# A change to a kernel

A Trainium2 kernel in Tile. Each change is traced through the code before it is run; then its result is given, and at the end why.

## The inputs

From the reference program:

~~~python
D_MODEL = 1024
BATCH = 1
SEQ = 512
DEPTH = 1
MEM_LEN = 256
HG_HEADS = 4
HG_KEY_DIM = 128
HG_VAL_DIM = 128
HG_CHUNK = 64
HG_QK = HG_HEADS * HG_KEY_DIM
HG_V = HG_HEADS * HG_VAL_DIM
SB_HEADS = 8
SB_HEAD_DIM = 64
SB_W = SB_HEADS * SB_HEAD_DIM
SB_BLOCK = 128
XA_HEADS = 4
XA_HEAD_DIM = D_MODEL // XA_HEADS
XA_W = XA_HEADS * XA_HEAD_DIM
N_GROUPS = 4
EXPERTS_PER_GROUP = 4
N_EXPERTS = N_GROUPS * EXPERTS_PER_GROUP
TOP_K_INNER = 2
EXPERT_FF = 512
IN_SPLITS = (HG_QK, HG_QK, HG_V, HG_V, SB_W, SB_W, SB_W, D_MODEL, D_MODEL)
N_IN = HG_QK * 2 + HG_V * 2 + SB_W * 3 + D_MODEL * 2
LN_EPS = 1e-5
RMS_EPS = 1e-6
DN_ALPHA = (2 * DEPTH) ** 0.25
DN_BETA = (8 * DEPTH) ** -0.25
kernel_name = "hybrid_hgrn2_stickbreaking_hmoe_deepnorm"
_drawn_inputs = setup_inputs
def setup_inputs(seed: int = 0) -> dict:
    key = jax.random.key(seed)
    ks = jax.random.split(key, 32)
    f32 = jnp.float32
    def nrm(k, shape, scale):
        return jax.random.normal(k, shape, f32) * scale
    def gain(k, shape):
        return jnp.ones(shape, f32) + 0.02 * jax.random.normal(k, shape, f32)
    return {
        "x": nrm(ks[0], (BATCH, SEQ, D_MODEL), 1.0),
        "mem": nrm(ks[1], (BATCH, MEM_LEN, D_MODEL), 1.0),
        "ln_in_g": gain(ks[2], (D_MODEL,)),
        "ln_in_b": nrm(ks[3], (D_MODEL,), 0.02),
        "w_in": nrm(ks[4], (DEPTH, D_MODEL, N_IN), D_MODEL ** -0.5),
        "hg_lb_logits": nrm(ks[5], (DEPTH + 1, HG_QK), 0.1),
        "hg_norm_g": gain(ks[6], (DEPTH, HG_VAL_DIM)),
        "w_branch_a": nrm(ks[7], (DEPTH, HG_V, D_MODEL), HG_V ** -0.5 * DN_BETA),
        "w_branch_b": nrm(ks[8], (DEPTH, SB_W, D_MODEL), SB_W ** -0.5 * DN_BETA),
        "w_mix_out": nrm(ks[9], (DEPTH, D_MODEL, D_MODEL), D_MODEL ** -0.5 * DN_BETA),
        "ln1_g": gain(ks[10], (DEPTH, D_MODEL)),
        "ln1_b": nrm(ks[11], (DEPTH, D_MODEL), 0.02),
        "xa_wq": nrm(ks[12], (DEPTH, D_MODEL, XA_W), D_MODEL ** -0.5),
        "xa_wk": nrm(ks[13], (DEPTH, D_MODEL, XA_W), D_MODEL ** -0.5),
        "xa_wv": nrm(ks[14], (DEPTH, D_MODEL, XA_W), D_MODEL ** -0.5 * DN_BETA),
        "xa_wo": nrm(ks[15], (DEPTH, XA_W, D_MODEL), XA_W ** -0.5 * DN_BETA),
        "ln2_g": gain(ks[16], (DEPTH, D_MODEL)),
        "ln2_b": nrm(ks[17], (DEPTH, D_MODEL), 0.02),
        "router_wg": nrm(ks[18], (DEPTH, D_MODEL, N_GROUPS), D_MODEL ** -0.5),
        "router_bg": nrm(ks[19], (DEPTH, N_GROUPS), 0.01),
        "router_we": nrm(ks[20], (DEPTH, D_MODEL, N_EXPERTS), D_MODEL ** -0.5),
        "router_be": nrm(ks[21], (DEPTH, N_EXPERTS), 0.01),
        "moe_w1": nrm(ks[22], (DEPTH, N_EXPERTS, D_MODEL, EXPERT_FF), D_MODEL ** -0.5),
        "moe_w3": nrm(ks[23], (DEPTH, N_EXPERTS, D_MODEL, EXPERT_FF), D_MODEL ** -0.5),
        "moe_w2": nrm(ks[24], (DEPTH, N_EXPERTS, EXPERT_FF, D_MODEL), EXPERT_FF ** -0.5 * DN_BETA),
        "ln3_g": gain(ks[25], (DEPTH, D_MODEL)),
        "ln3_b": nrm(ks[26], (DEPTH, D_MODEL), 0.02),
    }
def setup_inputs(seed=0):
    import zlib
    import numpy as np
    out = dict(_drawn_inputs(seed))
    spreads = {}
    factors = {'hg_lb_logits': 4.735,
     'hg_norm_g': 27.669,
     'router_bg': 22.019,
     'router_be': 34.094,
     'ln3_g': 21.811,
     'ln3_b': 21.869}
    for name, (base, spread) in spreads.items():
        noise = np.random.default_rng([zlib.crc32(name.encode()), seed]).standard_normal(out[name].shape)
        drawn = base * np.exp(spread * noise) if base else spread * noise
        out[name] = __import__('jax').numpy.asarray(drawn.astype(out[name].dtype))
    for name, factor in factors.items():
        out[name] = (out[name] * factor).astype(out[name].dtype)
    return out
~~~

## The kernel

This version passes the check below. Parts that the changes do not touch are left out, as marked.

~~~python
from contextlib import ExitStack
import concourse.bass as bass
import concourse.tile as tile
from concourse import mybir
from concourse._compat import with_exitstack
F32 = mybir.dt.float32
F32R = mybir.dt.float32r
BF = mybir.dt.bfloat16
I8 = mybir.dt.int8
I32 = mybir.dt.int32
AF = mybir.ActivationFunctionType
ALU = mybir.AluOpType
AX = mybir.AxisListType
P = 128
T = 512
NT = 4
D = 1024
ALPHA = 2.0 ** 0.25
class Weights:
    def __init__(self, nc, ahead):
        self.nc, self.ahead = nc, ahead
        self.src, self.raw_free, self.raw, self.parts = [], [], {}, {}
        self.out_free, self.placed, self.own = [], {}, {}
        self.loaded = self.split = 0
    def add(self, ap):
        self.src.append(ap)
        return len(self.src) - 1
    def buffers(self, raw=(), out=()):
        self.raw_free += raw
        self.out_free += out
        self.load()
    def load(self):
        while self.raw_free and self.loaded < len(self.src):
            ap, buf = self.src[self.loaded], self.raw_free.pop(0)
            self.nc.sync.dma_start(buf.rearrange("p (k n) -> p k n", n=ap.shape[-1]), ap)
            self.raw[self.loaded] = buf
            self.loaded += 1
# ... lines 38 to 54 left out
    def get(self, j):
        self.prepare(j + self.ahead)
        return self.parts[j]
    def done(self, j):
        del self.parts[j]
        if j in self.own:
            self.out_free.append(self.own.pop(j))
@with_exitstack
def tile_kernel(ctx, tc, x, mem, ln_in_g, ln_in_b, w_in, hg_lb_logits, hg_norm_g, w_branch_a, w_branch_b,
# ... lines 64 to 68 left out
    pp = ctx.enter_context(tc.tile_pool(name="pp", bufs=1))
    ps = ctx.enter_context(tc.tile_pool(name="ps", bufs=4, space=bass.MemoryType.PSUM))
    def tap(name, ap):
        if dbg and name in dbg:
            nc.sync.dma_start(dbg[name], ap)
# ... lines 74 to 76 left out
    W = Weights(nc, 2)
    def block(w, c0, nk):
        return [W.add(w[2 * q * P:(2 * q + 2) * P, c0:c0 + 512].rearrange("(k p) n -> p k n", p=P))
                for q in range(nk // 2)]
# ... lines 81 to 97 left out
    def acc():
        return ps.tile([P, 512], F32, tag="acc", name=nc.get_next_instruction_name() + "_acc")
    def msp():
        return ps.tile([P, 512], F32, tag="ms", name=nc.get_next_instruction_name() + "_ms")
    def slot(i, shape, dt=F32, name=None):
        return pp.tile(shape, dt, tag=f"slot{i}", name=name)
    def work(name, shape, dt=F32, bufs=2):
        return pp.tile(shape, dt, tag=name, bufs=bufs, name=nc.get_next_instruction_name() + name)
    xres = pp.tile([P, NT, D], F32, name="xres")
# ... lines 107 to 111 left out
    ones = pp.tile([1, P], F32, name="ones")
    nc.vector.memset(ones, 1.0)
    gb_in = pp.tile([P, 2, D], F32, tag="gb", name="gb_in")
    for i in range(4):
        a = ps.tile([P, 512], F32, tag="acc", name=f"gbacc{i}")
        nc.tensor.matmul(a, ones, gb_row.rearrange("p a d -> p (a d)")[:, i * 512:(i + 1) * 512], start=True, stop=True)
        nc.scalar.copy(gb_in[:, i // 2, (i % 2) * 512:(i % 2 + 1) * 512], a)
    def row_bcast(ap, n):
        return bass.AP(tensor=ap.tensor, offset=ap.offset, ap=[[0, P], [1, n]])
    def load_gb(g, b):
        t = pp.tile([P, 2, D], F32, tag="gb", name=nc.get_next_instruction_name() + "gb")
        nc.gpsimd.dma_start(t[:, 0], row_bcast(g, D))
        nc.gpsimd.dma_start(t[:, 1], row_bcast(b, D))
        return t[:, 0], t[:, 1]
    raws = pp.tile([P, 4, 1024], F32, name="raws")
    outs = pp.tile([P, 4, 2, 1024], F32R, name="outs")
# ... lines 128 to 130 left out
    ident = pp.tile([P, P], F32, name="ident")
    nc.gpsimd.memset(ident, 1.0)
    nc.gpsimd.affine_select(ident, ident, pattern=[[-1, P]], compare_op=ALU.is_equal, fill=0.0, base=0,
                            channel_multiplier=1)
    mhalf = pp.tile([P, 16], F32, name="mhalf")
    nc.gpsimd.memset(mhalf, -0.5)
    lbl = pp.tile([P, 2, 4], F32, name="lbl")
    for r in range(2):
        nc.gpsimd.dma_start(lbl[:, r], hg_lb_logits[r].rearrange("(h p) -> p h", p=P))
    normg = pp.tile([P, P], F32, name="normg")
    nc.gpsimd.dma_start(normg, row_bcast(hg_norm_g, P))
    masks = pp.tile([P, 7, 64], I8, name="masks")
# ... lines 143 to 147 left out
        nc.gpsimd.affine_select(mk, mk, pattern=[[-2 * m, nb], [0, m]], compare_op=ALU.is_ge, fill=0.0, base=0,
                                channel_multiplier=1)
        nc.gpsimd.affine_select(mk, mk, pattern=[[2 * m, nb], [0, m]], compare_op=ALU.is_gt, fill=0.0, base=m,
                                channel_multiplier=-1)
    def mm3(o, lh, ll, rh, rl, start, stop):
        nc.tensor.matmul(o, lh, rh, start=start, stop=False)
        nc.tensor.matmul(o, lh, rl, start=False, stop=False)
        nc.tensor.matmul(o, ll, rh, start=False, stop=stop)
    def split(hi, lo, src):
        nc.scalar.copy(hi, src)
        nc.vector.tensor_tensor(lo, src, hi.bitcast(F32), op=ALU.subtract)
    side = []
    def tick(n=1.0):
        for s in list(side):
            s[1] -= n
            while s[1] <= 0:
                try:
                    s[1] += next(s[0]) or 1
                except StopIteration:
                    side.remove(s)
                    break
    def begin(gen, wait=0):
        side.append([gen, wait])
    def finish(gen=None):
        while side:
            tick()
    def rsqrt(o, v):
        nc.gpsimd.tensor_tensor(o, v, mhalf[:, :v.shape[-1]], op=ALU.pow)
    def layer_norm(xt, gb):
        st = work("bnst", [P, 2, 6])
        for i in range(2):
            nc.vector.bn_stats(st[:, i], xt[:, i * 512:(i + 1) * 512])
        mv = work("bnmv", [P, 4])
        nc.vector.bn_aggr(mv[:, 0:2], st.rearrange("p a b -> p (a b)"))
        nc.vector.tensor_scalar(mv[:, 2:3], mv[:, 1:2], 1e-5, None, op0=ALU.add)
        rsqrt(mv[:, 3:4], mv[:, 2:3])
        nc.vector.scalar_tensor_tensor(xt, xt, mv[:, 0:1], gb[0], op0=ALU.subtract, op1=ALU.mult)
        nc.vector.scalar_tensor_tensor(xt, xt, mv[:, 3:4], gb[1], op0=ALU.mult, op1=ALU.add)
    def transposed(xt, hi, lo, t, nk=8):
        for q in range(nk // 4):
            p = msp()
            for i in range(4):
                nc.tensor.transpose(p[:, i * P:(i + 1) * P], xt[:, (4 * q + i) * P:(4 * q + i + 1) * P], ident)
            pv = p.rearrange("p (k n) -> p k n", n=P)
            split(hi[q][:, :, t * P:(t + 1) * P], lo[q][:, :, t * P:(t + 1) * P], pv)
    def piece(a, qi, qn, w, xh, xl, nk=2):
        for kk in range(nk):
            k = nk * qi + kk
            mm3(a, xh(k), xl(k), w[0][:, kk], w[1][:, kk], k == 0, k == nk * qn - 1)
    def natural(qs, xh, xl, evac, tiles=range(NT)):
        accs = [acc() for t in tiles]
        for qi, j in enumerate(qs):
            w = W.get(j)
            for t, a in zip(tiles, accs):
                piece(a, qi, len(qs), w, lambda k: xh(k, t), lambda k: xl(k, t))
                if j == qs[-1]:
                    evac(t, a)
                tick()
            W.done(j)
    def natural_major(qss, xh, xl, evac, before=None):
# ... lines 208 to 233 left out
    hTl = [slot(i + 2, [P, 4, T], F32R, name=f"hTl{i}") for i in (0, 1)]
    def cols(ts):
        return lambda k, t: ts[k // 4][:, k % 4, t * P:(t + 1) * P]
    def rows(ts):
        return lambda k: ts[k // 4][:, k % 4]
    V = slot(4, [P, NT, 512], name="hgV")
    def start_tile(t):
        transposed(xres[:, t], hTh, hTl, t)
        if t + 1 < NT:
            layer_norm(xres[:, t + 1], (gb_in[:, 0], gb_in[:, 1]))
# ... lines 244 to 247 left out
    lb = pp.tile([P, 8], F32, name="lb")
    lbm = pp.tile([P, 4], F32, name="lbm")
# ... lines 250 to 256 left out
    FF = slot(5, [P, 4, T], name="hgF")
    K = slot(7, [P, 4, T], name="hgK")
    Q = slot(8, [P, 4, T], name="hgQ")
    ST = slot(9, [P, 4, 4, P], name="hgST")
    def ev_f(h, a):
        sg = work("w2k", [P, T], bufs=7)
        nc.scalar.activation(sg, a, AF.Sigmoid)
        nc.vector.tensor_scalar(FF[:, h], sg, lb[:, 4 + h:5 + h], lb[:, h:h + 1], op0=ALU.mult, op1=ALU.add)
        nc.vector.tensor_scalar(K[:, h], FF[:, h], -1.0, 1.0, op0=ALU.mult, op1=ALU.add)
# ... lines 266 to 275 left out
    G = slot(10, [P, NT, 512], name="hgG")
    oTa_h = oTa_l = None
    def hgrn():
# ... lines 279 to 311 left out
        tc_ = pp.tile([P, 16], F32, name="tchunk")
# ... lines 313 to 316 left out
        S = None
        for c in range(4):
# ... lines 319 to 332 left out
            if c < 3:
# ... lines 334 to 345 left out
                S = S2
# ... lines 347 to 360 left out
    QS = slot(11, [P, 4, T], name="sbQ")
    KS = slot(12, [P, 4, T], name="sbK")
    VS = slot(13, [P, NT, 512], name="sbV")
    def ev_g(t, a):
        sg = work("w2k", [P, T], bufs=7)
        nc.scalar.activation(sg, a, AF.Sigmoid)
        nc.vector.tensor_tensor(sg, a, sg, op=ALU.mult)
        nc.vector.tensor_tensor(G[:, t].rearrange("p (h v) -> p h v", v=P), sg.rearrange("p (h v) -> p h v", v=P),
                                normg[:, None, :].to_broadcast([P, 4, P]), op=ALU.mult)
# ... lines 370 to 373 left out
    Y = [pp.tile([P, 4, T], F32, tag="gb", name="ya0"), None]
# ... lines 375 to 404 left out
        def turn(pr, e, b):
            if b == 0:
                AT[pr, e] = slot((4, 7)[e], [P, 4, T], name=f"sbAT{pr}{e}")
            be = wts.pop((pr, e, b))
            n = (b + 1) * P
            tp = msp()
            for j in range(b + 1):
                nc.tensor.transpose(tp[:, j * P:(j + 1) * P], be[:, j * P:(j + 1) * P], ident)
            nc.scalar.copy(AT[pr, e][:, :b + 1, b * P:n], tp[:, :n].rearrange("p (j n) -> p j n", n=P))
        def values(pr, e):
            h = 2 * pr + e
            es = slice(64 * e, 64 * e + 64)
            if e == 0:
                o[pr] = msp()
            for j in range(4):
                nc.tensor.matmul(o[pr][es, j * P:], VS[:, j, h * 64:(h + 1) * 64], AT[pr, e][:, j, j * P:],
                                 start=j == 0, stop=j == 3)
            if e == 1:
                split(oTb_h[:, pr], oTb_l[:, pr], o[pr])
# ... lines 424 to 435 left out
    for cb in range(2):
        trans(q_ba[cb], lambda k: oTa_h[:, k], lambda k: oTa_l[:, k],
              lambda m, a: nc.vector.tensor_tensor(Y[cb][:, m], Y[cb][:, m], a, op=ALU.mult))
    gt = [slot(5 + cb, [P, 4, T], name=f"gateb{cb}") for cb in range(2)]
    for cb in range(2):
        trans(q_gb[cb], rows(hTh), rows(hTl), lambda m, a: nc.scalar.activation(gt[cb][:, m], a, AF.Sigmoid))
    finish()
    tap("ma0", Y[0])
# ... lines 444 to 448 left out
    for cb in range(2):
        def ev_b(m, a):
            g = gt[cb][:, m]
            nc.vector.tensor_tensor(g, g, a, op=ALU.mult)
            nc.vector.tensor_tensor(g, g, Y[cb][:, m], op=ALU.add)
            split(mTh[cb][:, m], mTl[cb][:, m], g)
        trans(q_bb[cb], lambda k: oTb_h[:, k], lambda k: oTb_l[:, k], ev_b)
    tap("m", mTh[0].bitcast(F32))
    gb1 = load_gb(ln1_g, ln1_b)
    def residual(cb):
        def ev(t, a):
            s = xres[:, t, cb * 512:(cb + 1) * 512]
            nc.vector.scalar_tensor_tensor(s, s, ALPHA, a, op0=ALU.mult, op1=ALU.add)
        return ev
    meTh = slot(9, [P, 8, 256], F32R, name="meTh")
    meTl = slot(10, [P, 8, 256], F32R, name="meTl")
    def mem_side():
        yield 4
        for t in range(2):
            transposed(memt[:, t], [meTh[:, 0:4], meTh[:, 4:8]], [meTl[:, 0:4], meTl[:, 4:8]], t)
            yield 2
    begin(mem_side())
    natural(q_mix[0], cols(mTh), cols(mTl), residual(0))
    finish()
    def ev_mix1(c, t, a):
        residual(1)(t, a)
        layer_norm(xres[:, t], gb1)
# ... lines 476 to 483 left out
    def x1_side():
        yield 8
        for t in range(NT):
            transposed(xres[:, t], x1h, x1l, t)
            yield 4
    begin(x1_side())
    for cb in range(2):
        trans(q_k[cb], lambda k: meTh[:, k], lambda k: meTl[:, k],
              lambda m, a: split(KXh[:, 4 * cb + m], KXl[:, 4 * cb + m], a), n=256)
    def project_v(cb):
        cs = slice(cb * 512, (cb + 1) * 512)
        natural(q_v[cb], lambda k, t: meTh[:, k, t * P:(t + 1) * P], lambda k, t: meTl[:, k, t * P:(t + 1) * P],
                lambda t, a: split(VXh[:, t, cs], VXl[:, t, cs], a), tiles=range(2))
    project_v(0)
    finish()
    gb2 = load_gb(ln2_g, ln2_b)
    qT, oX = {}, {}
    def project_q(hp):
        for i in range(2):
            qT[2 * hp + i] = slot(((4, 7), (11, 12))[hp][i], [P, 2, 2, T], F32R, name=f"qX{hp}{i}")
        def ev_q(m, a):
            t = qT[2 * hp + m // 2]
            split(t[:, 0, m % 2], t[:, 1, m % 2], a)
        trans(q_xq[hp], rows(x1h), rows(x1l), ev_q)
    PT = {}
    def scores(h):
        pt = [msp(), msp()]
        for tp in range(2):
            s = msp()
            for u in range(2):
                t = 2 * tp + u
                for kk in range(2):
                    mm3(s[:, u * 256:(u + 1) * 256], qT[h][:, 0, kk, t * P:(t + 1) * P],
                        qT[h][:, 1, kk, t * P:(t + 1) * P], KXh[:, 2 * h + kk], KXl[:, 2 * h + kk], kk == 0, kk == 1)
            mx = work("xamx", [P, 8], bufs=4)
            nc.vector.tensor_reduce(mx[:, 0:2], s.rearrange("p (u m) -> p u m", u=2), op=ALU.max, axis=AX.X)
            nc.vector.tensor_scalar(mx[:, 2:4], mx[:, 0:2], -1.0 / 16, None, op0=ALU.mult)
            ex = work("w2k", [P, 512], bufs=7)
            for u in range(2):
                us = slice(u * 256, (u + 1) * 256)
                nc.scalar.activation(ex[:, us], s[:, us], AF.Exp, bias=mx[:, 2 + u:3 + u], scale=1.0 / 16,
                                     accum_out=mx[:, 4 + u:5 + u])
            nc.vector.reciprocal(mx[:, 6:8], mx[:, 4:6])
            for u in range(2):
                us = slice(u * 256, (u + 1) * 256)
                nc.vector.tensor_scalar(ex[:, us], ex[:, us], mx[:, 6 + u:7 + u], None, op0=ALU.mult)
            yield 3
            for u in range(2):
                t = 2 * tp + u
                for mc in range(2):
                    nc.tensor.transpose(pt[mc][:, t * P:(t + 1) * P], ex[:, u * 256 + mc * P:u * 256 + (mc + 1) * P],
                                        ident)
        PT[h] = []
        for mc in range(2):
# ... lines 538 to 540 left out
            PT[h].append((hi, lo))
        yield 2
    def attend(h):
        oX[h] = slot((4, 7, 11, 12)[h], [P, 2, 2, T], F32R, name=f"oX{h}")
        for vc in range(2):
            o = msp()
            c0 = h * 256 + vc * P
            for mc in range(2):
                mm3(o, VXh[:, mc, c0:c0 + P], VXl[:, mc, c0:c0 + P], *PT[h][mc], mc == 0, mc == 1)
            split(oX[h][:, 0, vc], oX[h][:, 1, vc], o)
            yield 1
    def cross(heads):
        for h in heads:
            yield from scores(h)
            yield from attend(h)
    project_q(0)
    begin(cross((0, 1)))
    project_q(1)
    finish()
    def cross2():
        yield from scores(2)
        yield from scores(3)
    begin(cross2())
    for i, j in enumerate(q_wo[0]):
        w = slot(i, [P, 2, 1024], F32R, name=f"wo{i}")
        W.placed[j] = (w[:, 0], w[:, 1])
# ... lines 567 to 572 left out
    def oc(part):
        return lambda k, t: oX[k // 2][:, part, k % 2, t * P:(t + 1) * P]
    m13 = slot(13, [P, 2 * D], name="m13")
    used = [0]
    def take(shape, dt=F32):
        n = 1
        for d in shape:
            n *= d
        w = n if dt != BF else n // 2
        t = m13[:, used[0]:used[0] + w]
        used[0] += w
        t = t if dt == F32 else t.bitcast(dt)
        names = "abc"[:len(shape)]
        if len(shape) == 1:
            return t
        return t.rearrange(f"p ({' '.join(names)}) -> p {' '.join(names)}", **{n: d for n, d in zip(names, shape)})
    wr = take([8, 20], F32)
    nc.gpsimd.dma_start(wr[:, :, 0:4], router_wg[0].rearrange("(k p) n -> p k n", p=P))
    nc.gpsimd.dma_start(wr[:, :, 4:20], router_we[0].rearrange("(k p) n -> p k n", p=P))
    rbias = take([20], F32)
    nc.gpsimd.dma_start(rbias[:, 0:4], row_bcast(router_bg, 4))
    nc.gpsimd.dma_start(rbias[:, 4:20], row_bcast(router_be, 16))
    w4 = take([4], F32)
    nc.gpsimd.iota(w4, pattern=[[-1, 4]], base=4, channel_multiplier=0, allow_small_or_imprecise_dtypes=True)
    off_row = take([1], F32)
    nc.gpsimd.iota(off_row, pattern=[[0, 1]], base=0, channel_multiplier=1, allow_small_or_imprecise_dtypes=True)
    slots_b = take([P], BF)
    nc.gpsimd.iota(slots_b, pattern=[[1, P]], base=0, channel_multiplier=0, allow_small_or_imprecise_dtypes=True)
    ones_b = take([P], BF)
    nc.gpsimd.memset(ones_b, 1.0)
    tri_b = take([P], BF)
    nc.gpsimd.memset(tri_b, 1.0)
    nc.gpsimd.affine_select(tri_b, tri_b, pattern=[[1, P]], compare_op=ALU.is_gt, fill=0.0, base=0,
                            channel_multiplier=-1)
    cols_b = take([NT, 16, 8], BF)
    nc.gpsimd.iota(cols_b[:, :, :, 0], pattern=[[0, NT], [0, 16]], base=0, channel_multiplier=1,
                   allow_small_or_imprecise_dtypes=True)
    nc.gpsimd.iota(cols_b[:, :, :, 1], pattern=[[P, NT], [0, 16]], base=0, channel_multiplier=0,
                   allow_small_or_imprecise_dtypes=True)
    nc.gpsimd.memset(cols_b[:, :, :, 2], -4096.0)
    nc.gpsimd.memset(cols_b[:, :, :, 7], 0.0)
    W.buffers([s[:, i] for s in [slot(i, [P, 2, D], name=f"ring{i}") for i in (5, 6, 9)] for i in range(2)])
    x2T = slot(10, [P, 2, 8, P], name="x2T")
    x2d = tc.dram_tile([T, D], F32, name="x2d")
    yd = tc.dram_tile([2 * T, D], F32, name="yd")
    NE = 16
    M12 = take([NT, 2, NE], F32)
    Mb = take([NT, NE], BF)
    pm = take([NT, NE], F32)
    rt = {}
    def route_in(t):
        nc.gpsimd.dma_start(x2d[t * P:(t + 1) * P], xres[:, t])
        for q in range(2):
            p = msp()
            for i in range(4):
                nc.tensor.transpose(p[:, i * P:(i + 1) * P], xres[:, t, (4 * q + i) * P:(4 * q + i + 1) * P], ident)
            nc.scalar.copy(x2T[:, t % 2, 4 * q:4 * q + 4].rearrange("p k n -> p (k n)"), p)
    rtp = {}
    def route_scores(t):
        p = rtp[t] = msp()
        for k in range(8):
            nc.tensor.matmul(p[:, 0:20], x2T[:, t % 2, k], wr[:, k], start=k == 0, stop=k == 7)
    def first_max(oh, v, mx, tmp, m2):
        n = v.shape[1]
        nc.vector.tensor_reduce(mx, v, op=ALU.max, axis=AX.X)
        nc.vector.tensor_tensor(tmp, v, mx[:, :, None].to_broadcast([P, n, 4]), op=ALU.is_equal)
        nc.vector.tensor_tensor(tmp, tmp, w4[:, None, :].to_broadcast([P, n, 4]), op=ALU.mult)
        nc.vector.tensor_reduce(m2, tmp, op=ALU.max, axis=AX.X)
        nc.vector.tensor_tensor(oh, tmp, m2[:, :, None].to_broadcast([P, n, 4]), op=ALU.is_equal)
    def route_choose(t):
        s = rt[t] = work("rts", [P, 9, 20])
        L, tmp, oh, oh2 = (s[:, i].rearrange("p (j k) -> p j k", k=4) for i in (0, 1, 2, 3))
        mx, m2 = s[:, 4, 0:5], s[:, 4, 8:13]
        nc.vector.tensor_tensor(s[:, 0], rtp[t][:, 0:20], rbias, op=ALU.add)
        nc.vector.tensor_reduce(mx, L, op=ALU.max, axis=AX.X)
        nc.vector.tensor_tensor(L, L, mx[:, :, None].to_broadcast([P, 5, 4]), op=ALU.subtract)
        nc.scalar.activation(s[:, 0], s[:, 0], AF.Exp)
        nc.vector.tensor_reduce(mx, L, op=ALU.add, axis=AX.X)
        nc.vector.reciprocal(mx, mx)
        nc.vector.tensor_tensor(L, L, mx[:, :, None].to_broadcast([P, 5, 4]), op=ALU.mult)
        first_max(oh, L, s[:, 5, 0:5], tmp, m2)
        nc.vector.scalar_tensor_tensor(s[:, 0], s[:, 2], -2.0, s[:, 0], op0=ALU.mult, op1=ALU.add)
        first_max(oh2[:, 1:5], L[:, 1:5], s[:, 5, 6:10], tmp[:, 1:5], m2[:, 1:5])
        gh = s[:, 2, 0:4, None].to_broadcast([P, 4, 4])
        for r, o in ((0, oh), (1, oh2)):
            nc.vector.tensor_tensor(M12[:, t, r].rearrange("p (j k) -> p j k", k=4), gh, o[:, 1:5], op=ALU.mult)
        nc.vector.tensor_tensor(Mb[:, t], M12[:, t, 0], M12[:, t, 1], op=ALU.add)
    ohs = {}
    def route_place(t):
        p = msp()
        for u in range(t):
            nc.tensor.matmul(p[:, 0:NE], ones_b, Mb[:, u], start=u == 0, stop=False)
        nc.tensor.matmul(p[:, 0:NE], tri_b, Mb[:, t], start=t == 0, stop=True)
        nc.vector.scalar_tensor_tensor(pm[:, t], p[:, 0:NE], 1.0, Mb[:, t], op0=ALU.add, op1=ALU.mult)
        nc.vector.tensor_scalar(pm[:, t], pm[:, t], -1.0, None, op0=ALU.add)
        for e in range(2):
            if t == 0:
                ohs[e] = work("sbk", [P, NT, P], BF)
            one_hot(e, t)
    def one_hot(e, t):
        nc.vector.tensor_scalar(ohs[e][:, t], slots_b, pm[:, t, e:e + 1], None, op0=ALU.is_equal)
    def route_gates(t):
        s = rt[t]
        nc.vector.tensor_tensor(s[:, 6, 0:4], s[:, 5, 1:5], s[:, 5, 6:10], op=ALU.add)
        nc.vector.reciprocal(s[:, 6, 0:4], s[:, 6, 0:4])
        nc.vector.tensor_tensor(s[:, 6, 4:8], s[:, 5, 1:5], s[:, 6, 0:4], op=ALU.mult)
        nc.vector.tensor_tensor(s[:, 6, 8:12], s[:, 5, 6:10], s[:, 6, 0:4], op=ALU.mult)
        nc.vector.tensor_scalar(s[:, 6, 4:12], s[:, 6, 4:12], s[:, 5, 0:1], None, op0=ALU.mult)
        g = [s[:, 7, 0:NE], s[:, 8, 0:NE]]
        for r in range(2):
            nc.vector.tensor_tensor(g[r].rearrange("p (j k) -> p j k", k=4),
                                    M12[:, t, r].rearrange("p (j k) -> p j k", k=4),
                                    s[:, 6, 4 + 4 * r:8 + 4 * r, None].to_broadcast([P, 4, 4]), op=ALU.mult)
        nc.vector.tensor_tensor(g[0], g[0], g[1], op=ALU.add)
        both, first = (s[:, i].rearrange("p (j k) -> p j k", k=4)[:, 1:5] for i in (2, 3))
        nc.vector.tensor_tensor(both, s[:, 2].rearrange("p (j k) -> p j k", k=4)[:, 1:5], first, op=ALU.add)
        first_max(first, both, s[:, 6, 12:16], s[:, 1].rearrange("p (j k) -> p j k", k=4)[:, 1:5], s[:, 6, 16:20])
        nc.vector.tensor_tensor(both, both, first, op=ALU.subtract)
        nc.vector.tensor_tensor(cols_b[:, t, :, 3].rearrange("p (j k) -> p j k", k=4), both,
                                s[:, 2, 0:4, None].to_broadcast([P, 4, 4]), op=ALU.mult)
        for i in range(3):
            nc.vector.tensor_copy(cols_b[:, t, :, 4 + i], g[i % 2])
            if i < 2:
                nc.vector.tensor_tensor(g[(i + 1) % 2], g[i % 2], cols_b[:, t, :, 4 + i], op=ALU.subtract)
    gidx = take([NE], I32)
    sidx = take([NE], I32)
    gate = take([NE], F32)
    slf = take([3, NE])
    def rows_of(info, g, red):
        nc.vector.tensor_reduce(red, info[:, :, 0:3], op=ALU.add, axis=AX.X)
        nc.vector.tensor_scalar(g, red, 4096.0, None, op0=ALU.add)
    def outs_of(info, s, w, red, f):
        nc.vector.scalar_tensor_tensor(f, info[:, :, 3], float(T), red, op0=ALU.mult, op1=ALU.add)
        nc.vector.tensor_scalar(red, red, 0.0, off_row, op0=ALU.is_equal, op1=ALU.mult)
        nc.vector.scalar_tensor_tensor(s, f, 4096.0, red, op0=ALU.add, op1=ALU.add)
        nc.vector.tensor_reduce(w, info[:, :, 4:7], op=ALU.add, axis=AX.X)
    def sums(p, oh, col, c0, c1):
        for t in range(NT):
            nc.tensor.matmul(p[:, c0:c1], oh[:, t], col(t)[:, c0:c1], start=t == 0, stop=t == NT - 1)
    def dispatch(e):
        oh = ohs[e] = work("sbk", [P, NT, P], BF)
        for t in range(NT):
            one_hot(e, t)
        p = msp()
        sums(p, oh, lambda t: cols_b[:, t, e], 0, 7)
        info, es = p[:, 0:8].unsqueeze(1), slice(e, e + 1)
        rows_of(info, gidx[:, es], slf[:, 0, es])
        outs_of(info, sidx[:, es], gate[:, es], slf[:, 0, es], slf[:, 1, es])
    xy = slot(8, [P, 2, D], name="xy")
    xg, ys = xy[:, 0], xy[:, 1]
    nc.gpsimd.memset(xg, 0.0)
    def gather(e):
        nc.gpsimd.indirect_dma_start(out=xg, out_offset=None, in_=x2d[:, :],
                                     in_offset=bass.IndirectOffsetOnAxis(ap=gidx[:, e:e + 1], axis=0),
                                     bounds_check=T - 1, oob_is_err=False)
    def route(t):
        route_in(t)
        yield 1
        route_scores(t)
        yield 1
        route_choose(t)
        yield 3
        route_place(t)
        route_gates(t)
    def ev_wo(c, t, a):
        residual(c)(t, a)
        if c == 1:
            layer_norm(xres[:, t], gb2)
            if t < NT - 1:
                begin(route(t), 6)
    natural_major(q_wo, oc(0), oc(1), ev_wo)
    tap("x2", xres)
    finish()
    def more_ring(tags):
        for i in tags:
            r = slot(i, [P, 2, D], name=f"ring{i}")
            W.buffers([r[:, 0], r[:, 1]])
    more_ring((0, 1, 2, 3, 4, 11, 12))
    t = NT - 1
    route_in(t)
    route_scores(t)
    route_choose(t)
    route_place(t)
    early = [msp(), msp()]
    for e in range(2):
        sums(early[e], ohs[e], lambda t: cols_b[:, t, e], 0, 3)
        rows_of(early[e][:, 0:8].unsqueeze(1), gidx[:, e:e + 1], slf[:, 0, e:e + 1])
        if e == 0:
            gather(e)
    route_gates(t)
    for e in range(2):
        sums(early[e], ohs[e], lambda t: cols_b[:, t, e], 3, 7)
        es = slice(e, e + 1)
        outs_of(early[e][:, 0:8].unsqueeze(1), sidx[:, es], gate[:, es], slf[:, 0, es], slf[:, 1, es])
    more_ring((10,))
    W.buffers([xres[:, t] for t in range(NT)])
    gbr = pp.tile([P, 2, D], F32, tag="gb", name="ringgb")
    W.buffers([gbr[:, 0], gbr[:, 1]])
    xgT = slot(7, [P, 2, 8, P], F32R, name="xgT")
    def scatter(y, idx):
        nc.gpsimd.indirect_dma_start(out=yd[:, :], out_offset=bass.IndirectOffsetOnAxis(ap=idx, axis=0),
                                     in_=y, in_offset=None, bounds_check=2 * T - 1, oob_is_err=False)
    def turn_in(e):
        t = xgT
        for q in range(2):
            p = msp()
            for i in range(4):
                nc.tensor.transpose(p[:, i * P:(i + 1) * P], xg[:, (4 * q + i) * P:(4 * q + i + 1) * P], ident)
            split(t[:, 0, 4 * q:4 * q + 4], t[:, 1, 4 * q:4 * q + 4], p.rearrange("p (k n) -> p k n", n=P))
    turn_in(0)
    gather(1)
    hT = {}
    def up(e, qs):
        a = acc()
        for qi, j in enumerate(qs):
            piece(a, qi, 4, W.get(j), lambda k: xgT[:, 0, k], lambda k: xgT[:, 1, k])
            W.done(j)
            tick()
        return a
    def hidden(e):
        a = up(e, q_w1[e])
        sl = work("w2k", [P, T], bufs=7)
        nc.scalar.activation(sl, a, AF.Silu)
        b = up(e, q_w3[e])
        nc.vector.tensor_tensor(sl, sl, b, op=ALU.mult)
        return sl
    def turn_hidden(e, h):
        p = msp()
        for i in range(4):
            nc.tensor.transpose(p[:, i * P:(i + 1) * P], h[:, i * P:(i + 1) * P], ident)
        hT[e] = (work("w2k", [P, T], F32R, bufs=7), work("w2k", [P, T], F32R, bufs=7))
        split(*hT[e], p)
    def down(e):
        a = [acc(), acc()]
        hh, hl = hT.pop(e)
        for k, j in enumerate(q_w2[e]):
            wh, wl = W.get(j)
            for n in range(2):
                ns = slice(n * 512, (n + 1) * 512)
                mm3(a[n], hh[:, k * P:(k + 1) * P], hl[:, k * P:(k + 1) * P], wh[:, 0, ns], wl[:, 0, ns], k == 0,
                    k == 3)
# ... lines 814 to 818 left out
    def dispatch_side():
        for e in range(2, NE):
            dispatch(e)
            yield 8
    iota16 = take([NE])
    nc.gpsimd.iota(iota16, pattern=[[1, NE]], base=0, channel_multiplier=0, allow_small_or_imprecise_dtypes=True)
    blk = take([4, NE, 3])
    ev, bv, fl, cum = (blk[:, i] for i in range(4))
    nc.gpsimd.iota(ev, pattern=[[1, NE], [0, 3]], base=0, channel_multiplier=0, allow_small_or_imprecise_dtypes=True)
    nc.gpsimd.iota(bv, pattern=[[0, NE], [P, 3]], base=P, channel_multiplier=0, allow_small_or_imprecise_dtypes=True)
    nth = take([8])
    nc.gpsimd.iota(nth, pattern=[[1, 8]], base=1, channel_multiplier=0, allow_small_or_imprecise_dtypes=True)
    listed = take([2, 8])
    more = take([10], I32)
    def list_blocks():
        p = msp()
        for t in range(NT):
            nc.tensor.matmul(p[:, 0:NE], ones_b, Mb[:, t], start=t == 0, stop=t == NT - 1)
        cnt = work("rtL", [P, NE])
        nc.vector.tensor_copy(cnt, p[:, 0:NE])
        nc.vector.tensor_tensor(fl, cnt[:, :, None].to_broadcast([P, NE, 3]), bv, op=ALU.is_gt)
        f1, c1 = fl.rearrange("p a b -> p (a b)"), cum.rearrange("p a b -> p (a b)")
        nc.vector.tensor_tensor_scan(c1, f1, f1, 0.0, ALU.add, ALU.bypass)
        nc.vector.tensor_copy(more[:, 8:9], c1[:, 47:48])
        w = work("w2k", [P, 8, 48], bufs=7)
        hit = work("w2k", [P, 8, 48], bufs=7)
        nc.vector.tensor_tensor(hit, c1[:, None, :].to_broadcast([P, 8, 48]),
                                nth[:, :, None].to_broadcast([P, 8, 48]), op=ALU.is_equal)
        nc.vector.tensor_tensor(hit, hit, f1[:, None, :].to_broadcast([P, 8, 48]), op=ALU.mult)
        for i, v in enumerate((ev, bv)):
            nc.vector.tensor_tensor(w, hit, v.rearrange("p a b -> p (a b)")[:, None, :].to_broadcast([P, 8, 48]),
                                    op=ALU.mult)
            nc.vector.tensor_reduce(listed[:, i], w, op=ALU.add, axis=AX.X)
    def more_blocks():
        n = nc.values_load(more[0:1, 8:9], min_val=0, max_val=7)
        with tc.If(n > 0):
            with tc.For_i(0, n):
                one_block()
    def one_block():
        nc.vector.tensor_copy(more[:, 0:1], listed[:, 0, 0:1])
        e = nc.sync.value_load(more[0:1, 0:1], min_val=0, max_val=NE - 1)
        eq = pp.tile([P, NE], F32, name="ob_eq", tag="rtL", bufs=2)
        nc.vector.tensor_scalar(eq, iota16, listed[:, 0, 0:1], None, op0=ALU.is_equal)
        xo, xoT, *g2 = W.raw_free[:4]
        t3 = work("w2k", [P, NT, 8, NE], bufs=7)
        nc.vector.tensor_tensor(t3[:, :, 0], pm, eq[:, None, :].to_broadcast([P, NT, NE]), op=ALU.mult)
        nc.vector.tensor_tensor(t3[:, :, 1], Mb, eq[:, None, :].to_broadcast([P, NT, NE]), op=ALU.mult)
        nc.vector.tensor_tensor(t3[:, :, 0], t3[:, :, 0], t3[:, :, 1], op=ALU.add)
        po = work("ob64", [P, 64], bufs=1)
        nc.vector.tensor_reduce(po[:, 0:4], t3[:, :, 0], op=ALU.add, axis=AX.X)
        nc.vector.tensor_scalar(po[:, 0:4], po[:, 0:4], -1.0, listed[:, 1, 0:1], op0=ALU.add, op1=ALU.subtract)
        nc.vector.tensor_tensor(t3, cols_b.rearrange("p t e c -> p t c e"),
                                eq[:, None, None, :].to_broadcast([P, NT, 8, NE]), op=ALU.mult)
        nc.vector.tensor_reduce(po[:, 16:48].rearrange("p (t c) -> p t c", c=8), t3, op=ALU.add, axis=AX.X)
        cb = work("oh2", [P, NT, 8], BF, bufs=1)
        nc.vector.tensor_copy(cb, po[:, 16:48].rearrange("p (t c) -> p t c", c=8))
        oh = work("sbk", [P, NT, P], BF)
        for t in range(NT):
            nc.vector.tensor_scalar(oh[:, t], slots_b, po[:, t:t + 1], None, op0=ALU.is_equal)
        p = msp()
        sums(p, oh, lambda t: cb[:, t], 0, 7)
        ix = work("obx", [P, 2], I32, bufs=1)
        info = p[:, 0:8].unsqueeze(1)
        rows_of(info, ix[:, 0:1], po[:, 8:9])
        outs_of(info, ix[:, 1:2], po[:, 4:5], po[:, 8:9], po[:, 9:10])
        nc.gpsimd.memset(xo, 0.0)
        nc.gpsimd.indirect_dma_start(out=xo, out_offset=None, in_=x2d[:, :],
                                     in_offset=bass.IndirectOffsetOnAxis(ap=ix[:, 0:1], axis=0),
                                     bounds_check=T - 1, oob_is_err=False)
        for q in range(2):
            p = msp()
            for i in range(4):
                nc.tensor.transpose(p[:, i * P:(i + 1) * P], xo[:, (4 * q + i) * P:(4 * q + i + 1) * P], ident)
            nc.scalar.copy(xoT[:, q * 512:(q + 1) * 512], p)
        n = 0
        def fetch(src):
            nonlocal n
            w = g2[n % 2]
            n += 1
            nc.sync.dma_start(w.rearrange("p (k n) -> p k n", n=src.shape[-1]), src)
            return w
        def dyn(w, r0, r1):
            return w[0, bass.ds(e, 1), r0:r1].rearrange("e (k p) n -> p (e k) n", p=P)
        hs = []
        for w in (moe_w1, moe_w3):
            a = acc()
            for q in range(4):
                b = fetch(dyn(w, 2 * q * P, (2 * q + 2) * P))
                for kk in range(2):
                    k = 2 * q + kk
                    nc.tensor.matmul(a, xoT[:, k * P:(k + 1) * P], b[:, kk * 512:(kk + 1) * 512], start=k == 0,
                                     stop=k == 7)
            hs.append(a)
# ... lines 912 to 915 left out
        for i in range(4):
            nc.tensor.transpose(p[:, i * P:(i + 1) * P], h[:, i * P:(i + 1) * P], ident)
        ht = work("w2k", [P, T], bufs=7)
        nc.scalar.copy(ht, p)
        a = [acc(), acc()]
        for k in range(4):
            b = fetch(dyn(moe_w2, k * P, (k + 1) * P))
            for j in range(2):
                nc.tensor.matmul(a[j], ht[:, k * P:(k + 1) * P], b[:, j * 512:(j + 1) * 512], start=k == 0, stop=k == 3)
        for j in range(2):
            nc.scalar.activation(xo[:, j * 512:(j + 1) * 512], a[j], AF.Copy, scale=po[:, 4:5])
        scatter(xo, ix[:, 1:2])
        nx = work("ob64", [P, 64], bufs=1)
        nc.vector.tensor_copy(nx[:, 0:14].rearrange("p (a b) -> p a b", a=2), listed[:, :, 1:8])
        nc.vector.tensor_copy(listed[:, :, 0:7], nx[:, 0:14].rearrange("p (a b) -> p a b", a=2))
    begin(dispatch_side())
    for e in range(NE):
# ... lines 933 to 943 left out
        turn_hidden(e, h)
    free = list(W.raw_free)
    zs, gs, y0 = free[0:4], free[4:6], free[6:10]
    for i, v in enumerate((ln3_g, ln3_b)):
        nc.sync.dma_start(gs[i], row_bcast(v, D))
    for t in range(NT):
# ... lines 950 to 961 left out
_INS = ['x', 'mem', 'ln_in_g', 'ln_in_b', 'w_in', 'hg_lb_logits', 'hg_norm_g', 'w_branch_a', 'w_branch_b',
        'w_mix_out', 'ln1_g', 'ln1_b', 'xa_wq', 'xa_wk', 'xa_wv', 'xa_wo', 'ln2_g', 'ln2_b', 'router_wg',
        'router_bg', 'router_we', 'router_be', 'moe_w1', 'moe_w3', 'moe_w2', 'ln3_g', 'ln3_b']
_OUTS = [((1, 512, 1024), 'float32')]
def kernel(**inputs):
# ... lines 967 to 970 left out
    from concourse.bass_utils import run_bass_kernel_spmd as _run
    nc = _bacc.Bacc("TRN2", target_bir_lowering=False, num_devices=1)
    arrays, args = {}, []
    for name in _INS:
        a = _np.ascontiguousarray(inputs[name])
        arrays[f"in_{name}_dram"] = a
        args.append(nc.dram_tensor(f"in_{name}_dram", a.shape, _mybir.dt.from_np(a.dtype), kind="ExternalInput").ap())
    for i, (shape, dtype) in enumerate(_OUTS):
        dt = _mybir.dt.from_np(_np.dtype(dtype))
        args.append(nc.dram_tensor(f"out_{i}_dram", shape, dt, kind="ExternalOutput").ap())
    with _tile.TileContext(nc) as tc:
        tile_kernel(tc, *args)
    r = _run(nc, [arrays], core_ids=[0])
    got = tuple(r.results[0][f"out_{i}_dram"] for i in range(len(_OUTS)))
    return got[0]
~~~

## The check

Each version is built for the chip and then run in the instruction-level simulator with its race detector on. The run must end, and the outputs must be finite and agree with the reference within bounds. A version can fail by a data race, a semaphore race, a deadlock, NaN or inf, wrong values, a read of memory that it has not written, or a refusal by the build. The simulator fills memory that was never written with NaN and refuses most reads of bytes that still belong to an earlier tile. Tile gives a tile its slot at its first write; tiles of one tag take their slots in the order in which the code first writes them, while other ready work may be reordered; a deadlock over slots is found when the kernel is built.

## Change 1, to the kernel above

~~~diff
--- before.py
+++ after.py
@@ -582,7 +582,7 @@
         t = m13[:, used[0]:used[0] + w]
         used[0] += w
         t = t if dt == F32 else t.bitcast(dt)
-        names = "abc"[:len(shape)]
+        names = "abcd"[:len(shape)]
         if len(shape) == 1:
             return t
         return t.rearrange(f"p ({' '.join(names)}) -> p {' '.join(names)}", **{n: d for n, d in zip(names, shape)})
@@ -597,7 +597,7 @@
     off_row = take([1], F32)
     nc.gpsimd.iota(off_row, pattern=[[0, 1]], base=0, channel_multiplier=1, allow_small_or_imprecise_dtypes=True)
     slots_b = take([P], BF)
-    nc.gpsimd.iota(slots_b, pattern=[[1, P]], base=0, channel_multiplier=0, allow_small_or_imprecise_dtypes=True)
+    nc.gpsimd.iota(slots_b, pattern=[[1, P]], base=1, channel_multiplier=0, allow_small_or_imprecise_dtypes=True)
     ones_b = take([P], BF)
     nc.gpsimd.memset(ones_b, 1.0)
     tri_b = take([P], BF)
@@ -616,84 +616,100 @@
     x2d = tc.dram_tile([T, D], F32, name="x2d")
     yd = tc.dram_tile([2 * T, D], F32, name="yd")
     NE = 16
-    M12 = take([NT, 2, NE], F32)
     Mb = take([NT, NE], BF)
     pm = take([NT, NE], F32)
-    rt = {}
+    logits = take([NT, 5, 4])
+    rw = take([6, NT, 5, 4])
+    rmx = take([3, NT, 5])
     def route_in(t):
         nc.gpsimd.dma_start(x2d[t * P:(t + 1) * P], xres[:, t])
         for q in range(2):
             p = msp()
             for i in range(4):
                 nc.tensor.transpose(p[:, i * P:(i + 1) * P], xres[:, t, (4 * q + i) * P:(4 * q + i + 1) * P], ident)
-            nc.scalar.copy(x2T[:, t % 2, 4 * q:4 * q + 4].rearrange("p k n -> p (k n)"), p)
+            o = x2T[:, t % 2, 4 * q:4 * q + 4].rearrange("p k n -> p (k n)")
+            if q == 0:
+                nc.scalar.copy(o, p)
+            else:
+                nc.vector.tensor_copy(o, p)
     rtp = {}
     def route_scores(t):
         p = rtp[t] = msp()
         for k in range(8):
             nc.tensor.matmul(p[:, 0:20], x2T[:, t % 2, k], wr[:, k], start=k == 0, stop=k == 7)
+    def route_logits(t):
+        nc.vector.tensor_tensor(logits[:, t], rtp[t][:, 0:20].rearrange("p (j k) -> p j k", k=4),
+                                rbias.rearrange("p (j k) -> p j k", k=4), op=ALU.add)
     def first_max(oh, v, mx, tmp, m2):
-        n = v.shape[1]
+        b = [P] + list(v.shape[1:])
         nc.vector.tensor_reduce(mx, v, op=ALU.max, axis=AX.X)
-        nc.vector.tensor_tensor(tmp, v, mx[:, :, None].to_broadcast([P, n, 4]), op=ALU.is_equal)
-        nc.vector.tensor_tensor(tmp, tmp, w4[:, None, :].to_broadcast([P, n, 4]), op=ALU.mult)
+        nc.vector.tensor_tensor(tmp, v, mx.unsqueeze(3).to_broadcast(b), op=ALU.is_equal)
+        nc.vector.tensor_tensor(tmp, tmp, w4[:, None, None, :].to_broadcast(b), op=ALU.mult)
         nc.vector.tensor_reduce(m2, tmp, op=ALU.max, axis=AX.X)
-        nc.vector.tensor_tensor(oh, tmp, m2[:, :, None].to_broadcast([P, n, 4]), op=ALU.is_equal)
-    def route_choose(t):
-        s = rt[t] = work("rts", [P, 9, 20])
-        L, tmp, oh, oh2 = (s[:, i].rearrange("p (j k) -> p j k", k=4) for i in (0, 1, 2, 3))
-        mx, m2 = s[:, 4, 0:5], s[:, 4, 8:13]
-        nc.vector.tensor_tensor(s[:, 0], rtp[t][:, 0:20], rbias, op=ALU.add)
-        nc.vector.tensor_reduce(mx, L, op=ALU.max, axis=AX.X)
-        nc.vector.tensor_tensor(L, L, mx[:, :, None].to_broadcast([P, 5, 4]), op=ALU.subtract)
-        nc.scalar.activation(s[:, 0], s[:, 0], AF.Exp)
-        nc.vector.tensor_reduce(mx, L, op=ALU.add, axis=AX.X)
-        nc.vector.reciprocal(mx, mx)
-        nc.vector.tensor_tensor(L, L, mx[:, :, None].to_broadcast([P, 5, 4]), op=ALU.mult)
-        first_max(oh, L, s[:, 5, 0:5], tmp, m2)
-        nc.vector.scalar_tensor_tensor(s[:, 0], s[:, 2], -2.0, s[:, 0], op0=ALU.mult, op1=ALU.add)
-        first_max(oh2[:, 1:5], L[:, 1:5], s[:, 5, 6:10], tmp[:, 1:5], m2[:, 1:5])
-        gh = s[:, 2, 0:4, None].to_broadcast([P, 4, 4])
-        for r, o in ((0, oh), (1, oh2)):
-            nc.vector.tensor_tensor(M12[:, t, r].rearrange("p (j k) -> p j k", k=4), gh, o[:, 1:5], op=ALU.mult)
-        nc.vector.tensor_tensor(Mb[:, t], M12[:, t, 0], M12[:, t, 1], op=ALU.add)
+        nc.vector.tensor_tensor(oh, tmp, m2.unsqueeze(3).to_broadcast(b), op=ALU.is_equal)
+    def rtile(i, ts):
+        return rw[:, i, ts]
+    def experts(x):
+        return x.rearrange("p t (j k) -> p t j k", k=4)
+    def route_choose(ts):
+        L, tmp, oh, oh2, both = logits[:, ts], rtile(0, ts), rtile(1, ts), rtile(2, ts), rtile(3, ts)
+        n = L.shape[1]
+        flat = lambda x: x.rearrange("p t j k -> p (t j k)")
+        first_max(oh, L, rmx[:, 0, ts], tmp, rmx[:, 2, ts])
+        nc.vector.scalar_tensor_tensor(flat(both), flat(oh), -3.0e38, flat(L), op0=ALU.mult, op1=ALU.add)
+        first_max(oh2[:, :, 1:5], both[:, :, 1:5], rmx[:, 1, ts, 1:5], tmp[:, :, 1:5], rmx[:, 2, ts, 1:5])
+        nc.vector.tensor_tensor(both[:, :, 1:5], oh[:, :, 1:5], oh2[:, :, 1:5], op=ALU.add)
+        gh = oh[:, :, 0, :, None].to_broadcast([P, n, 4, 4])
+        nc.vector.tensor_tensor(experts(Mb[:, ts]), both[:, :, 1:5], gh, op=ALU.mult)
     ohs = {}
-    def route_place(t):
+    def route_place(ts):
         p = msp()
-        for u in range(t):
-            nc.tensor.matmul(p[:, 0:NE], ones_b, Mb[:, u], start=u == 0, stop=False)
-        nc.tensor.matmul(p[:, 0:NE], tri_b, Mb[:, t], start=t == 0, stop=True)
-        nc.vector.scalar_tensor_tensor(pm[:, t], p[:, 0:NE], 1.0, Mb[:, t], op0=ALU.add, op1=ALU.mult)
-        nc.vector.tensor_scalar(pm[:, t], pm[:, t], -1.0, None, op0=ALU.add)
+        n = ts.stop - ts.start
+        for t in range(ts.start, ts.stop):
+            o = p[:, (t - ts.start) * NE:(t - ts.start + 1) * NE]
+            for u in range(t):
+                nc.tensor.matmul(o, ones_b, Mb[:, u], start=u == 0, stop=False)
+            nc.tensor.matmul(o, tri_b, Mb[:, t], start=t == 0, stop=True)
+        nc.vector.scalar_tensor_tensor(pm[:, ts], p[:, 0:n * NE].rearrange("p (t e) -> p t e", e=NE), 1.0, Mb[:, ts],
+                                       op0=ALU.add, op1=ALU.mult)
         for e in range(2):
-            if t == 0:
+            if ts.start == 0:
                 ohs[e] = work("sbk", [P, NT, P], BF)
-            one_hot(e, t)
+            for t in range(ts.start, ts.stop):
+                one_hot(e, t)
     def one_hot(e, t):
         nc.vector.tensor_scalar(ohs[e][:, t], slots_b, pm[:, t, e:e + 1], None, op0=ALU.is_equal)
-    def route_gates(t):
-        s = rt[t]
-        nc.vector.tensor_tensor(s[:, 6, 0:4], s[:, 5, 1:5], s[:, 5, 6:10], op=ALU.add)
-        nc.vector.reciprocal(s[:, 6, 0:4], s[:, 6, 0:4])
-        nc.vector.tensor_tensor(s[:, 6, 4:8], s[:, 5, 1:5], s[:, 6, 0:4], op=ALU.mult)
-        nc.vector.tensor_tensor(s[:, 6, 8:12], s[:, 5, 6:10], s[:, 6, 0:4], op=ALU.mult)
-        nc.vector.tensor_scalar(s[:, 6, 4:12], s[:, 6, 4:12], s[:, 5, 0:1], None, op0=ALU.mult)
-        g = [s[:, 7, 0:NE], s[:, 8, 0:NE]]
-        for r in range(2):
-            nc.vector.tensor_tensor(g[r].rearrange("p (j k) -> p j k", k=4),
-                                    M12[:, t, r].rearrange("p (j k) -> p j k", k=4),
-                                    s[:, 6, 4 + 4 * r:8 + 4 * r, None].to_broadcast([P, 4, 4]), op=ALU.mult)
-        nc.vector.tensor_tensor(g[0], g[0], g[1], op=ALU.add)
-        both, first = (s[:, i].rearrange("p (j k) -> p j k", k=4)[:, 1:5] for i in (2, 3))
-        nc.vector.tensor_tensor(both, s[:, 2].rearrange("p (j k) -> p j k", k=4)[:, 1:5], first, op=ALU.add)
-        first_max(first, both, s[:, 6, 12:16], s[:, 1].rearrange("p (j k) -> p j k", k=4)[:, 1:5], s[:, 6, 16:20])
-        nc.vector.tensor_tensor(both, both, first, op=ALU.subtract)
-        nc.vector.tensor_tensor(cols_b[:, t, :, 3].rearrange("p (j k) -> p j k", k=4), both,
-                                s[:, 2, 0:4, None].to_broadcast([P, 4, 4]), op=ALU.mult)
+    def route_gates(ts):
+        L, tmp, oh, oh2, both, g1 = logits[:, ts], rtile(0, ts), rtile(1, ts), rtile(2, ts), rtile(3, ts), rtile(4, ts)
+        first, g2 = rtile(5, ts), both
+        n = L.shape[1]
+        b4, b5 = [P, n, 4, 4], [P, n, 5, 4]
+        gh = oh[:, :, 0, :, None].to_broadcast(b4)
+        first_max(first[:, :, 1:5], both[:, :, 1:5], rmx[:, 2, ts, 1:5], tmp[:, :, 1:5], rmx[:, 2, ts, 1:5])
+        nc.vector.tensor_tensor(first[:, :, 1:5], both[:, :, 1:5], first[:, :, 1:5], op=ALU.subtract)
+        nc.vector.tensor_tensor(cols_b[:, ts, :, 3].rearrange("p t (j k) -> p t j k", k=4), first[:, :, 1:5], gh,
+                                op=ALU.mult)
+        nc.vector.tensor_tensor(tmp, L, rmx[:, 0, ts].unsqueeze(3).to_broadcast(b5), op=ALU.subtract)
+        nc.scalar.activation(tmp.rearrange("p t j k -> p (t j k)"), tmp.rearrange("p t j k -> p (t j k)"), AF.Exp)
+        nc.vector.tensor_reduce(rmx[:, 2, ts], tmp, op=ALU.add, axis=AX.X)
+        nc.vector.tensor_tensor(first, tmp, oh2, op=ALU.mult)
+        nc.vector.tensor_reduce(rmx[:, 1, ts, 1:5], first[:, :, 1:5], op=ALU.add, axis=AX.X)
+        nc.vector.tensor_scalar(rmx[:, 0, ts, 1:5], rmx[:, 1, ts, 1:5], 1.0, None, op0=ALU.add)
+        nc.vector.tensor_tensor(rmx[:, 0, ts, 1:5], rmx[:, 0, ts, 1:5],
+                                rmx[:, 2, ts, 0:1].to_broadcast([P, n, 4]), op=ALU.mult)
+        nc.vector.reciprocal(rmx[:, 0, ts, 1:5], rmx[:, 0, ts, 1:5])
+        nc.vector.tensor_tensor(rmx[:, 1, ts, 1:5], rmx[:, 1, ts, 1:5], rmx[:, 0, ts, 1:5], op=ALU.mult)
+        for r, (o, g) in enumerate(((oh, g1), (oh2, g2))):
+            nc.vector.tensor_tensor(g[:, :, 1:5], o[:, :, 1:5], rmx[:, r, ts, 1:5].unsqueeze(3).to_broadcast(b4),
+                                    op=ALU.mult)
+        nc.vector.tensor_tensor(g1[:, :, 1:5], g1[:, :, 1:5], g2[:, :, 1:5], op=ALU.add)
+        nc.vector.tensor_tensor(g1[:, :, 1:5], g1[:, :, 1:5], gh, op=ALU.mult)
+        g = [g1[:, :, 1:5], g2[:, :, 1:5]]
         for i in range(3):
-            nc.vector.tensor_copy(cols_b[:, t, :, 4 + i], g[i % 2])
+            c = experts(cols_b[:, ts, :, 4 + i])
+            nc.vector.tensor_copy(c, g[i % 2])
             if i < 2:
-                nc.vector.tensor_tensor(g[(i + 1) % 2], g[i % 2], cols_b[:, t, :, 4 + i], op=ALU.subtract)
+                nc.vector.tensor_tensor(g[(i + 1) % 2], g[i % 2], c, op=ALU.subtract)
     gidx = take([NE], I32)
     sidx = take([NE], I32)
     gate = take([NE], F32)
@@ -729,11 +745,15 @@
         route_in(t)
         yield 1
         route_scores(t)
-        yield 1
-        route_choose(t)
-        yield 3
-        route_place(t)
-        route_gates(t)
+        yield 2
+        route_logits(t)
+        if t == 1:
+            yield 2
+            ts = slice(0, 2)
+            route_choose(ts)
+            yield 3
+            route_place(ts)
+            route_gates(ts)
     def ev_wo(c, t, a):
         residual(c)(t, a)
         if c == 1:
@@ -747,19 +767,25 @@
         for i in tags:
             r = slot(i, [P, 2, D], name=f"ring{i}")
             W.buffers([r[:, 0], r[:, 1]])
-    more_ring((0, 1, 2, 3, 4, 11, 12))
+    more_ring((0, 1))
     t = NT - 1
     route_in(t)
     route_scores(t)
-    route_choose(t)
-    route_place(t)
+    route_logits(t)
+    ts = slice(2, 4)
+    route_choose(ts)
+    route_place(ts)
     early = [msp(), msp()]
     for e in range(2):
         sums(early[e], ohs[e], lambda t: cols_b[:, t, e], 0, 3)
         rows_of(early[e][:, 0:8].unsqueeze(1), gidx[:, e:e + 1], slf[:, 0, e:e + 1])
         if e == 0:
             gather(e)
-    route_gates(t)
+    hold = slot(2, [P, 2, D], name="ring2")
+    nc.vector.memset(hold[:, 0, 0:1], 0.0)
+    W.buffers([hold[:, 0], hold[:, 1]])
+    more_ring((3, 4, 11, 12))
+    route_gates(ts)
     for e in range(2):
         sums(early[e], ohs[e], lambda t: cols_b[:, t, e], 3, 7)
         es = slice(e, e + 1)
@@ -862,11 +888,9 @@
         xo, xoT, *g2 = W.raw_free[:4]
         t3 = work("w2k", [P, NT, 8, NE], bufs=7)
         nc.vector.tensor_tensor(t3[:, :, 0], pm, eq[:, None, :].to_broadcast([P, NT, NE]), op=ALU.mult)
-        nc.vector.tensor_tensor(t3[:, :, 1], Mb, eq[:, None, :].to_broadcast([P, NT, NE]), op=ALU.mult)
-        nc.vector.tensor_tensor(t3[:, :, 0], t3[:, :, 0], t3[:, :, 1], op=ALU.add)
         po = work("ob64", [P, 64], bufs=1)
         nc.vector.tensor_reduce(po[:, 0:4], t3[:, :, 0], op=ALU.add, axis=AX.X)
-        nc.vector.tensor_scalar(po[:, 0:4], po[:, 0:4], -1.0, listed[:, 1, 0:1], op0=ALU.add, op1=ALU.subtract)
+        nc.vector.tensor_scalar(po[:, 0:4], po[:, 0:4], listed[:, 1, 0:1], None, op0=ALU.subtract)
         nc.vector.tensor_tensor(t3, cols_b.rearrange("p t e c -> p t c e"),
                                 eq[:, None, None, :].to_broadcast([P, NT, 8, NE]), op=ALU.mult)
         nc.vector.tensor_reduce(po[:, 16:48].rearrange("p (t c) -> p t c", c=8), t3, op=ALU.add, axis=AX.X)
~~~

### Trace

1. Hunks in order.
- `take`: names "abcd", four free dims allowed.
- `slots_b` iota base 0 to 1: values 1..128.
- `M12`, `rt` and tag "rts" go; new views of `m13`: `logits` [4,5,4], `rw` [6,4,5,4], `rmx` [3,4,5].
- `route_in`: the q=1 evacuation of an "ms" tile moves to VectorE.
- New `route_logits`; `first_max` on 4-D operands; `route_choose(ts)` picks on raw logits, writes `rw` 0..3, `rmx`, `Mb`.
- `route_place(ts)`: two tiles in one "ms" bank, `pm` without the -1.
- `route_gates(ts)`: rewritten on `rw` 0..5, `rmx`, `cols_b` columns 3..6.
- `route(t)`: choose, place and gates only at t == 1.
- Tail: `more_ring((0, 1))`, `ts = slice(2, 4)`, `hold` in slot2, the remaining rings later.
- `one_block`: position from `pm` alone.

2. Does `m13` (2048 fp32 words per partition) hold the takes? Before routing: wr 160, rbias 20, w4 4, off_row 1, three bf16 [P] at 64 each = 192, cols_b 256: 633. Then Mb 32, pm 64, logits 80, rw 480, rmx 60: 1349. Then gidx, sidx, gate 48, slf 48, iota16 16, blk 192, nth 8, listed 16, more 10: 1687 words, 6748 of 8192 bytes. It fits, and every offset is word aligned. The bytes of `rw` and `rmx` are fresh parts of `m13`: no memset or DMA covers them, so they hold whatever was there until routing writes them.

3. Slot numbering. `pm = (p + 1.0) * Mb`: a routed token has its 1-based rank, an unrouted one 0. `slots_b` is 1..128, exact in bf16, so 0 matches no slot and rank r matches column r-1. In `one_block`, `po = pm - listed[:, 1, 0]` with base 128, 256 or 384: rank 129 gives 1, column 0; an unrouted token gives -128. The old form `(pm + Mb) - 1 - base` is replaced consistently.

4. `route_in`. ScalarE reads the q=0 tile, VectorE the q=1 tile; these are two `msp()` tiles, hence two banks. Both write fp32 into disjoint k ranges of `x2T[:, t % 2]`, read by `route_scores`. VectorE has one PSUM input here, which is legal. `route_logits` likewise has one PSUM input, `rtp[t][:, 0:20]`, all written by the 8 matmuls, and `rbias` in SBUF.

5. Are `logits[:, 0]` and `logits[:, 1]` traced before `route_choose(slice(0, 2))`? `route(0)` begins at `ev_wo(1, 0)` with wait 6 and needs 3 further ticks to reach `route_logits(0)`. `route(1)` begins later with the same delays plus `yield 2`, and `tick` walks `side` in list order, so tile 0 comes first. `route(2)` has ended at the latest by the end of `finish()`, before `route_logits(3)` and `route_choose(slice(2, 4))`. The tick spacing in `natural_major` is left out, but the order holds for any spacing.

6. `route_choose(slice(0, 2))`, writers:
- First `first_max`: `oh` = `rw[:, 1, 0:2]` whole, `tmp` = `rw[:, 0, 0:2]` whole, `rmx[:, 0]` and `rmx[:, 2]` all 5 groups.
- `both` whole: `oh * -3.0e38 + L`, finite in fp32 (limit about 3.4e38). The flat views are contiguous 40-word runs.
- Second `first_max(oh2[:, :, 1:5], ...)`: writes `oh2` only for j = 1..4. For `rw[:, 2, 0]` that is words 4..19 of 20; words 0..3 (j = 0) stay unwritten, and the same for t = 1.
- `Mb[:, ts]` = two-hot times `gh`, the group one-hot.
Softmax is monotone, so the selection agrees with the old one apart from rounding ties.

7. `route_place`: two groups in one bank. The Trainium skill, "PSUM — Partial Sum Buffer", states that a first matmul clears the written-bits of the whole bank but not the data, and that matmuls complete in program order. ts = 0:2: t=0 is one matmul, start and stop, columns 0:16. t=1: u=0 start, columns 16:32, then tri accumulates. The clear hits columns 0:16 after that group has ended. ts = 2:4: t=2 has u=0 start, u=1, tri; t=3 has u=0 start, u=1, u=2, tri. The groups never interleave, so the VectorE read of `p[:, 0:32]` sees both sums. `ohs[0]`, `ohs[1]` are taken once at `ts.start == 0` under "sbk" with bufs 2; tiles 2 and 3 are filled in the tail before `sums`.

8. `route_gates(slice(0, 2))`, line by line.
- `first_max(first[..1:5], both[..1:5], rmx[:, 2, ts, 1:5], tmp, rmx[:, 2, ts, 1:5])`: mx and m2 alias, but mx is consumed by the is_equal before m2 overwrites it. `first` then holds the second-index expert, times `gh` into column 3.
- `tmp = L - rmx[:, 0]`, Exp, sum into `rmx[:, 2, ts]`: all operands are written.
- `nc.vector.tensor_tensor(first, tmp, oh2, op=ALU.mult)`: the operands are unsliced, [P, 2, 5, 4]. Who wrote `oh2[:, :, 0]`? `oh2` = `rtile(2, ts)`; its only writer is the sliced `first_max` of step 6. No other line addresses `rw[:, 2]`, and `hold`'s memset is in slot2. In `m13`, `rw` starts at word 633+32+64+80 = 809, `rw[:, 2, 0, 0]` is words 969..972 and `rw[:, 2, 1, 0]` words 989..992. These are read without a write under the name `m13`.
- The old code did not meet this read before a write in the same way: `both` and `first` were sliced `[:, 1:5]` for rows 2 and 3, and `M12` used `o[:, 1:5]`.

9. Which failure follows? Slot 13 was held earlier by `VS = slot(13, [P, NT, 512])`, 2048 words, the same size as `m13`, and `values` reads it over j = 0..3 and all 8 heads, so all of it was written (the writer is in left-out lines). Words 969..972 thus still belong to an earlier tile, and the simulator refuses such a read. Were they NaN instead, the product would land in `first[:, :, 0]`, and the next line reduces only `first[:, :, 1:5]`, so nothing reaches the output. The fault is the read itself, and it recurs at ts = 2:4.

10. Gate values, for completeness. With e2 = exp(second - max) and S the group sum, `rmx[:, 0]` = 1/((1+e2)·S) and `rmx[:, 1]` = e2 times that: group probability 1/S times the renormalised pair. `g1` (`rw[:, 4]`) and `g2` are written on 1:5 before being read on 1:5. The three-way bf16 split is unchanged in effect.

11. Tail. Slots 2, 3, 4, 11, 12 join the ring later. `hold` is first written by a VectorE memset of one word, then by weight DMAs as a Tile-ordered write after write. No `W.get` occurs between `more_ring((0, 1))` and these calls in the printed lines. The earlier holders (`wo` slots, `oX`) are read in `natural_major`, traced before. "ms" pressure: `early` holds two of 4 slots, and `route_gates` takes none. Removed with "rts" are its slot-reuse waits; in `rw` and `rmx` the halves ts = 0:2 and 2:4 use disjoint bytes.

12. Weighing. The read of `oh2[:, :, 0]` in `route_gates` is certain on every schedule and is met at the first call, for tiles 0 and 1. Possible before it is a build refusal of the four-dim operands with broadcast steps; the Trainium skill does not say whether these builders refuse them. The forecast is a refused read of unwritten or stale bytes in `m13`.

Verdict before the run: it reads memory that it has not written, or goes out of bounds (chance of passing: 7 in 100).

### Result

The version read memory that it had not written, or went out of bounds.

~~~text
RuntimeError: Attempt to read data for sbuf tensor m13_4520 (id: 249) accessed memory that's potentially conflicting with
  - VXh_3426 (line 103, id: 198)
~~~

## Trying a fix

Step 8 found this fault: the unsliced product in `route_gates` reads `oh2[:, :, 0]`, never written under `m13`, the message's `m13_4520`. The earlier tile is `VXh_3426`, allocated at line 103, not step 9's `VS`. The repair limits all three operands to groups 1 to 4.

~~~diff
--- before.py
+++ after.py
@@ -693,5 +693,5 @@
         nc.scalar.activation(tmp.rearrange("p t j k -> p (t j k)"), tmp.rearrange("p t j k -> p (t j k)"), AF.Exp)
         nc.vector.tensor_reduce(rmx[:, 2, ts], tmp, op=ALU.add, axis=AX.X)
-        nc.vector.tensor_tensor(first, tmp, oh2, op=ALU.mult)
+        nc.vector.tensor_tensor(first[:, :, 1:5], tmp[:, :, 1:5], oh2[:, :, 1:5], op=ALU.mult)
         nc.vector.tensor_reduce(rmx[:, 1, ts, 1:5], first[:, :, 1:5], op=ALU.add, axis=AX.X)
         nc.vector.tensor_scalar(rmx[:, 0, ts, 1:5], rmx[:, 1, ts, 1:5], 1.0, None, op0=ALU.add)
~~~

`oh2`, `tmp` and `first` are then read only where they are written, and the following reduction needs exactly groups 1 to 4. The same line serves both halves. No tile, wait or word is added, and the other operands of `rw` and `rmx` are covered by earlier writes. The remaining risk is a fault later in the run that the refusal hid, in the new tail with `hold` or in routing ties; it weighs little. Chance of passing: 88 in 100.

The patched version passed the check.

The run confirms that limiting the product to groups 1 to 4 is enough for the check; the patched version was not run on a chip. The patch cures the fault: the read is gone, not hidden, and no order is added and no part of the change given up. The printed code shows no second place to mend. The pass does not prove each hunk of the change separately, and `hold` was never tested alone.

## Why change 1 failed

The deciding rule is the check's own: the simulator refuses most reads of bytes that still belong to an earlier tile, this one among them. Before the change, `o[:, 1:5]` and the sliced `both` and `first` kept every such read inside what had been written.

Only the checker objects. By the code, the stale product lands in `first[:, :, 0]`, which no line reads, so a chip's output would be unaffected (not run).

The trace in hindsight. Step 8 decided it; the word offsets of steps 2 and 8 recount correctly.

Step 9 is right that `VS` held slot 13 and that the bytes still belong to an earlier tile, but wrong in taking `VS` as their owner. That step guessed across left-out lines.

Step 8's "No other line addresses `rw[:, 2]`" is false: `route_choose` and the gate loop read `oh2[:, :, 1:5]`. No other line writes it.

Steps 5 and 11 also rested partly on left-out lines. The result settles step 12's doubt: the build accepted the four-dim broadcast operands. The trace named no second fault, and the patched version showed none.

To carry over. When a change carves new scratch views out of a reused slot and writes one through a slice such as `[:, :, 1:5]`, check that every reader stays inside what has been written by then, through that slice or by another write. A wider read that reaches bytes still belonging to an earlier tile is in most cases refused, even if the extra elements are discarded.
